# A change to a kernel

A Trainium2 kernel in raw Bass. Each change is traced through the code before it is run; then its result is given, and at the end why.

## The inputs

From the reference program:

~~~python
D_MODEL = 1024
BATCH = 1
SEQ = 256
DEPTH = 1
HEAD_DIM = 64
ROPE_THETA = 10000.0
NORM_EPS = 1e-6
NEG_INF = -1e30
NSA_HEADS = 8
NSA_KV_HEADS = 2
NSA_GROUP = NSA_HEADS // NSA_KV_HEADS
CMP_BLOCK = 32
CMP_STRIDE = 16
SLC_BLOCK = 64
SLC_TOPN = 16
WINDOW = 512
SLC_QBLOCK = 64
WIN_QBLOCK = 128
DSA_HEADS = 8
DSA_KV_RANK = 128
IDX_HEADS = 8
IDX_DIM = 64
DSA_TOPK = 256
DSA_QBLOCK = 128
PEER_HEADS = 8
PEER_KEYS = 128
PEER_EXPERTS = PEER_KEYS * PEER_KEYS
PEER_KEY_DIM = 128
PEER_HALF = PEER_KEY_DIM // 2
PEER_TOPK = 16
PEER_CHUNK = 128
NSA_Q_DIM = NSA_HEADS * HEAD_DIM
NSA_KV_DIM = NSA_KV_HEADS * HEAD_DIM
DSA_Q_DIM = DSA_HEADS * HEAD_DIM
IDX_Q_DIM = IDX_HEADS * IDX_DIM
IN_SPLITS = (NSA_Q_DIM, NSA_KV_DIM, NSA_KV_DIM, NSA_KV_DIM, NSA_KV_DIM, NSA_KV_DIM, NSA_KV_DIM,
             3 * NSA_HEADS, DSA_Q_DIM, DSA_KV_RANK, IDX_Q_DIM, IDX_DIM, IDX_HEADS, 2 * D_MODEL)
D_IN = sum(IN_SPLITS)
kernel_name = "hybrid_nsa_dsa_peer_adaln_block"
def setup_inputs(seed: int = 0) -> dict:
    key = jax.random.key(seed)
    ks = jax.random.split(key, 24)
    L, D = DEPTH, D_MODEL
    nrm = lambda k, shape, std: jax.random.normal(k, shape, jnp.float32) * std
    gain = lambda k, shape: 1.0 + 0.05 * jax.random.normal(k, shape, jnp.float32)
    return {
        "x": nrm(ks[0], (BATCH, SEQ, D), 1.0),
        "c": nrm(ks[1], (BATCH, D), 1.0),
        "ada_w": nrm(ks[2], (L, D, 6 * D), 0.5 * D ** -0.5),
        "ada_b": nrm(ks[3], (L, 6 * D), 0.01),
        "norm1_g": gain(ks[4], (L, D)),
        "w_in": nrm(ks[5], (L, D, D_IN), D ** -0.5),
        "cmp_pos": nrm(ks[6], (L, CMP_BLOCK, HEAD_DIM), 0.1),
        "cmp_w1_k": nrm(ks[7], (L, CMP_BLOCK, HEAD_DIM, HEAD_DIM), (CMP_BLOCK * HEAD_DIM) ** -0.5),
        "cmp_w2_k": nrm(ks[8], (L, HEAD_DIM, HEAD_DIM), HEAD_DIM ** -0.5),
        "cmp_w1_v": nrm(ks[9], (L, CMP_BLOCK, HEAD_DIM, HEAD_DIM), (CMP_BLOCK * HEAD_DIM) ** -0.5),
        "cmp_w2_v": nrm(ks[10], (L, HEAD_DIM, HEAD_DIM), HEAD_DIM ** -0.5),
        "kv_norm_g": gain(ks[11], (L, DSA_KV_RANK)),
        "w_uk": nrm(ks[12], (L, DSA_KV_RANK, HEAD_DIM), DSA_KV_RANK ** -0.5),
        "w_uv": nrm(ks[13], (L, DSA_KV_RANK, HEAD_DIM), DSA_KV_RANK ** -0.5),
        "w_br_nsa": nrm(ks[14], (L, NSA_Q_DIM, D), NSA_Q_DIM ** -0.5),
        "w_br_dsa": nrm(ks[15], (L, DSA_Q_DIM, D), DSA_Q_DIM ** -0.5),
        "w_out": nrm(ks[16], (L, D, D), D ** -0.5),
        "norm2_g": gain(ks[17], (L, D)),
        "peer_wq": nrm(ks[18], (L, D, PEER_HEADS * PEER_KEY_DIM), D ** -0.5),
        "peer_subkeys": nrm(ks[19], (L, PEER_HEADS, 2, PEER_KEYS, PEER_HALF), PEER_HALF ** -0.5),
        "peer_u": nrm(ks[20], (L, PEER_EXPERTS, D), D ** -0.5),
        "peer_v": nrm(ks[21], (L, PEER_EXPERTS, D), 0.5),
        "final_g": gain(ks[22], (D,)),
    }
def setup_inputs(seed=0):
    import zlib
    import numpy as np
    out = dict(_drawn_inputs(seed))
    spreads = {}
    factors = {'ada_b': 4.758,
     'norm1_g': 4.893,
     'cmp_pos': 7.117,
     'cmp_w1_k': 3.693,
     'cmp_w2_k': 3.697,
     'kv_norm_g': 8.0,
     'norm2_g': 3.009}
    for name, (base, spread) in spreads.items():
        noise = np.random.default_rng([zlib.crc32(name.encode()), seed]).standard_normal(out[name].shape)
        drawn = base * np.exp(spread * noise) if base else spread * noise
        out[name] = jnp.asarray(drawn.astype(out[name].dtype))
    for name, factor in factors.items():
        out[name] = (out[name] * factor).astype(out[name].dtype)
    return out
~~~

## The kernel

This version passes the check below. Parts that the changes do not touch are left out, as marked.

~~~python
from contextlib import ExitStack
import concourse.bass as bass
import numpy as np
from concourse import mybir
F32 = mybir.dt.float32
F32R = mybir.dt.float32r
I32 = mybir.dt.int32
U32 = mybir.dt.uint32
ALU = mybir.AluOpType
ACT = mybir.ActivationFunctionType
AX = mybir.AxisListType
P = 128
D = 1024
KT = D // P
T = 256
TT = T // P
DH = 64
HALF = DH // 2
HEADS = 8
# ... lines 20 to 23 left out
NCMP = T // CMP_STEP - 1
TOPK_DSA = min(256, T // 4)
KEYS = 128
# ... lines 27 to 46 left out
for _n, _w in (("c", KT), ("ada_b", 6 * KT), ("g1", KT), ("g2", KT), ("gf", KT), ("kvg", 1)):
    PAR[_n] = (_at, _at + _w)
    _at += _w
# ... lines 50 to 63 stand in the diff
WCOLS = KT * 512
QI, QD, QN = 0, 8, 16
# ... lines 66 to 71 left out
        c, tt = ROPES[r]
# ... lines 73 to 78 left out
    for tt in range(TT):
        jobs.append(("ckv", tt))
    for tt in range(TT):
# ... lines 82 to 86 left out
BRANCHES = (("slc", QN, KS, 1), ("win", QN, KW, 2), ("dsa", QD, KD, None))
UNITS = [(b, tt, hp) for tt in range(TT) for b in range(3) for hp in range(HEADS // 2)]
# ... lines 89 to 101 stand in the diff
OLD = [max((i for i in range(g) if SLOT[i] == SLOT[g]), default=None) for g in range(STEPS)]
SHARE = 6
ON_DVE = [v for v in range(FIRST_STEPS) if v % SHARE == SHARE // 2]
ON_PE = [v for v in range(STEPS) if v not in ON_DVE]
# ... lines 106 to 113 stand in the diff
    with ExitStack() as ctx:
        def sb(name, cols, parts=P, dt=F32):
# ... lines 116 to 124 left out
        mod = sb("mod", 6 * KT)
        scale1 = sb("scale1", KT)
        scale2 = sb("scale2", KT)
        silu = sb("silu", 3 * KT)
        ones = sb("ones", P)
# ... lines 130 to 138 left out
        def param(name):
            return par[:, PAR[name][0]:PAR[name][1]]
# ... lines 141 to 146 left out
        hT = tiles(arena[:, at:at + KT * T], KT)
# ... lines 148 to 151 left out
        q2T = tiles(arena[:, at + D:at + 2 * D], KT)
        sq2 = tiles(arena[:, at + 2 * D:at + 3 * D], KT)
        g2diag = arena[:, at:at + D]
        h2row = [extra[:, 11 * D:12 * D], arena[:, at + 3 * D:at + 4 * D]]
# ... lines 156 to 164 left out
        gates = [tiles(arena[:, at + tt * 16 * P:at + (tt + 1) * 16 * P], 16) for tt in range(TT)]
        sub = [arena[:, at + tt * 2048:at + (tt + 1) * 2048].rearrange("p (s n) -> p s n", n=KEYS) for tt in range(TT)]
# ... lines 167 to 173 left out
        rope_a = scr[:, 1088:1600]
        rope_b = scr[:, 1600:2112]
# ... lines 176 to 194 left out
        h2 = hT
# ... lines 196 to 201 left out
        skT = arena[:, 3 * WCOLS - D:3 * WCOLS]
# ... lines 203 to 221 left out
        weight = tk[:, at + STEPS:at + 2 * STEPS]
# ... lines 223 to 238 left out
        o_nsa = [ring[:, 3072 + i * 512:3072 + (i + 1) * 512] for i in range(2)]
        o_dsa = [rope_a, rope_b]
# ... lines 241 to 247 stand in the diff
        w1_in, w2_in, out_done = sem("w1_in"), sem("w2_in"), sem("out_done")
        w_in = [sem(f"w_in{s}") for s in range(WSLOTS)]
# ... lines 250 to 254 left out
        root_ready, h_ready, ada_done = sem("root_ready"), sem("h_ready"), sem("ada_done")
        ada_first, ada_summed, x_scaled = sem("ada_first"), sem("ada_summed"), sem("x_scaled")
        z_done, z_read, zv_ready, zk_ready = sem("z_done"), sem("z_read"), sem("zv_ready"), sem("zk_ready")
# ... lines 258 to 261 left out
        blk_ready, hid_done, hid_in, tanh_done = sem("blk_ready"), sem("hid_done"), sem("hid_in"), sem("tanh_done")
# ... lines 263 to 267 left out
        fill_done, fill_out = sem("fill_done"), sem("fill_out")
        o_ready, ot_done, ot_ready = sem("o_ready"), sem("ot_done"), sem("ot_ready")
        gates_ready, br_done, merged_ready = sem("gates_ready"), sem("br_done"), sem("merged_ready")
        mo_done, x1_ready, sq2_ready = sem("mo_done"), sem("x1_ready"), sem("sq2_ready")
        ssq2_ready, root2_ready, h2_ready = sem("ssq2_ready"), sem("root2_ready"), sem("h2_ready")
        h2_scaled = sem("h2_scaled")
        q2_done, q2_ready, sub_done, sub_ready = sem("q2_done"), sem("q2_ready"), sem("sub_done"), sem("sub_ready")
        top_ready, gate_exp, eid_ready = sem("top_ready"), sem("gate_exp"), sem("eid_ready")
        h2row_done, x1row_done, x1row_out = sem("h2row_done"), sem("x1row_done"), sem("x1row_out")
        h2row_out = sem("h2row_out")
        g2diag_ready, g2row_done, g2row_out = sem("g2diag_ready"), sem("g2row_done"), sem("g2row_out")
        g2_ready = sem("g2_ready")
# ... lines 280 to 282 left out
        def chunk(eng, kind, m):
            n = CHUNK_NO[kind, m]
            eng.wait_ge(w_in[SLOT_OF[n]], 16 * (USE_OF[n] + 1))
            return wslot[SLOT_OF[n]]
        def piece(eng, kind, m, j=0):
            n = LATE_NO[kind, m, j]
            eng.wait_ge(late_in[n % LSLOTS], 16 * (n // LSLOTS + 1))
# ... lines 290 to 297 stand in the diff
        def _(sp):
            sp.dma_start(par[:, :], A["par"]).then_inc(par_in, 16)
            sp.dma_start(x3, A["x"].rearrange("(k p) t -> p k t", p=P)).then_inc(x_in, 16)
            for n, (kind, m) in enumerate(LOADS):
                if BEFORE[n] is not None:
                    old, i = LOADS[BEFORE[n]]
                    sp.wait_ge(*{"ada": (ada_summed, i + 1), "win": (z_done, 2 * i + 2), "gate": (fill_done, 4 * i + 4)}[old])
# ... lines 305 to 310 left out
                sp.dma_start(dst, src).then_inc(w_in[SLOT_OF[n]], 16)
# ... lines 312 to 326 stand in the diff
            for n in range(TT + 1):
                sp.wait_ge(y_ready, n + 1)
                tt, half = (0, slice(0, D)) if n == 0 else (1, slice((n - 1) * 512, n * 512))
                sp.dma_start(out[tt * P:(tt + 1) * P, half], x2[tt][:, half]).then_inc(out_done, 16)
            sp.wait_ge(out_done, 16 * (TT + 1))
        @block.tensor
        def _(pe):
            def ada(m):
                pe.wait_ge(ada_summed, m + 1)
                if m < 4:
                    for c in range(4):
                        for i in range(2):
                            last = nc.tensor.matmul(B[7][:, 4 * m + c:4 * m + c + 1], ada_part[m % 2][i][:, c * P:(c + 1) * P],
                                                    ones[:, 0:1], start=(i == 0), stop=(i == 1))
# ... lines 341 to 347 stand in the diff
                for k in range(KT):
                    pe.wait_ge(ready, k + 1)
                    last = nc.tensor.matmul(B[bank][:, 0:T], ones[:, :], src[:, k, :], start=(k == 0), stop=(k == KT - 1))
# ... lines 351 to 355 left out
            def project(c, pos):
                w = chunk(pe, "win", c)[:, 0:KT * CHUNK_COLS[c]].rearrange("p (k n) -> p k n", k=KT)
                for tt in range(TT):
                    n = 2 * pos + tt
                    if pos in (2, 3):
                        pe.wait_ge(z_read, n - 3)
# ... lines 362 to 369 left out
            def job(n):
# ... lines 371 to 387 left out
                else:
                    tt, = what
# ... lines 390 to 395 stand in the diff
            for n in range(0, 4):
# ... lines 397 to 404 left out
            pe.wait_ge(w2_in, 48)
# ... lines 406 to 411 stand in the diff
                for l in range(CMP_LEN // 2):
                    last = nc.tensor.matmul(B[7][0:DH, 320 + 64 * v:320 + 64 * v + 2 * NCMP], w1[:, l, :], blk[:, v, l, :],
                                            start=(l == 0), stop=(l == CMP_LEN // 2 - 1))
            last.then_inc(hid_done, 1)
            for n in range(first_qn, len(JOBS)):
                job(n)
            for q in range(8):
                tt, hp = divmod(q, 4)
                ns = (tt + 1) * P
# ... lines 421 to 441 stand in the diff
            gate(1)
            pe.wait_ge(cmpkv_ready, 2)
            pe.wait_ge(relu_done, 8)
            for tt in range(TT):
                for h in range(HEADS):
# ... lines 447 to 450 left out
            for tt in range(TT):
                pe.wait_ge(pc_ready, tt + 1)
                nc.tensor.transpose(B[2 + tt][0:HEADS * NCMP, 0:P], pc[:, tt, :], ident).then_inc(pct_done, 1)
# ... lines 454 to 513 left out
            def branch(tt, m):
# ... lines 515 to 525 left out
                last.then_inc(br_done, 1)
            def mix_out(tt, m):
# ... lines 528 to 531 left out
                for k in range(KT):
# ... lines 533 to 543 stand in the diff
                    pe.wait_ge(q2_ready, KT * tt + m - 1)
                for k in range(KT):
                    if m == 0:
                        pe.wait_ge(h2_ready, KT * tt + k + 1)
# ... lines 548 to 563 stand in the diff
                return last
# ... lines 565 to 572 left out
                last.then_inc(v_used, 1)
# ... lines 574 to 598 stand in the diff
                if g - 1 in PE_NO:
                    value_step(g - 1)
                if g - BEHIND - 2 in UNIT_AT:
                    unit_transposes(UNIT_AT[g - BEHIND - 2])
                if g - 2 * BEHIND - 2 in UNIT_AT:
                    unit_output(UNIT_AT[g - 2 * BEHIND - 2])
                if g == AT_OT:
                    turn_outputs(1)
                if AT_BR <= g < AT_BR + 2 * KT and (g - AT_BR) % 2 == 0:
                    branch(1, (g - AT_BR) // 2)
# ... lines 609 to 630 stand in the diff
                    for half in range(2):
                        last = nc.tensor.matmul(B[half][:, :], ones[:, :], g2diag[:, half * 512:(half + 1) * 512],
# ... lines 633 to 635 left out
        def _(pool):
            for g in range(STEPS):
                if g in (0, 4):
# ... lines 639 to 648 stand in the diff
                elif old is not None:
                    pool.wait_ge(v_added, DVE_NO[old] + 1)
# ... lines 651 to 653 left out
        def _(act):
            steps = [0]
            def link(ins):
                steps[0] += 1
                ins.then_inc(act_step, 1)
                act.wait_ge(act_step, steps[0])
# ... lines 660 to 664 left out
            nc.scalar.activation(silu[:, KT:2 * KT], param("c"), ACT.Exp, scale=-1.0).then_inc(cexp, 1)
# ... lines 666 to 668 left out
            def ada_start(m):
                w = chunk(act, "ada", m).rearrange("p (k n) -> p k n", k=KT)
                if m >= 2:
                    act.wait_ge(ada_done, m - 1)
# ... lines 673 to 678 left out
            nc.scalar.activation(rstd[:, :], B[0][:, 0:T], ACT.Sqrt, bias=eps[:, 0:1], scale=1.0 / D).then_inc(root_ready, 1)
            for m in range(1, 4):
                ada_start(m)
            for k in range(KT):
                act.wait_ge(x_scaled, k + 1)
                nc.scalar.activation(hT[:, k, :], hT[:, k, :], ACT.Identity, bias=mod[:, k:k + 1]).then_inc(h_ready, 1)
# ... lines 685 to 703 left out
            for tt in range(TT):
                act.wait_ge(z_done, 4 + tt + 1)
                nc.scalar.activation(zv[:, tt, :], B[tt][:, :], ACT.Copy).then_inc(zv_ready, 1)
# ... lines 707 to 712 left out
            for n in range(8, len(JOBS)):
# ... lines 714 to 734 stand in the diff
                nc.scalar.activation(pc[:, tt, :], pc[:, tt, :], ACT.Exp, scale=DH ** -0.5).then_inc(cexp_done, 1)
            gate_copy(2)
            for tt in range(TT):
                act.wait_ge(pct_done, tt + 1)
                nc.scalar.activation(pcT[tt][0:HEADS * NCMP, :], B[2 + tt][0:HEADS * NCMP, 0:P], ACT.Copy).then_inc(pct_ready, 1)
# ... lines 740 to 748 left out
            def unit_pt(u):
# ... lines 750 to 753 left out
                nc.scalar.activation(pT[u % 2][:, 0:n], B[2 + u % 2][:, 0:n], ACT.Copy).then_inc(pt_ready, 1)
            def turn_copies(tt):
                for b in range(2):
                    act.wait_ge(ot_done, 2 * tt + b + 1)
                    nc.scalar.activation(oT[:, b, :, :], B[b][:, :].rearrange("p (k t) -> p k t", k=4), ACT.Copy).then_inc(ot_ready, 1)
# ... lines 759 to 762 left out
            def square2(tt, k):
                act.wait_ge(x1_ready, KT * tt + k + 1)
                nc.scalar.activation(sq2[:, k, :], x3[:, k, tt * P:(tt + 1) * P], ACT.Square).then_inc(sq2_ready, 1)
            def root2(tt):
                act.wait_ge(ssq2_ready, tt + 1)
                nc.scalar.activation(rstd[:, tt * P:(tt + 1) * P], B[2][:, 0:P], ACT.Sqrt, bias=eps[:, 0:1],
                                     scale=1.0 / D).then_inc(root2_ready, 1)
            def shift2(tt, k):
                h = h2[:, k, tt * P:(tt + 1) * P]
                act.wait_ge(h2_scaled, KT * tt + k + 1)
                nc.scalar.activation(h, h, ACT.Identity, bias=mod[:, 3 * KT + k:3 * KT + k + 1]).then_inc(h2_ready, 1)
# ... lines 774 to 789 stand in the diff
                if u >= 1:
                    unit_pt(u - 1)
                if u < EACH:
                    gate_copy(UNIT_GATE[u])
            act.wait_ge(fill_out, 16)
# ... lines 795 to 799 left out
                square2(0, k)
# ... lines 801 to 814 stand in the diff
                if v % BLOCK == 0:
                    act.wait_ge(w_ready, v // BLOCK + 1)
                if v in DVE_NO:
                    nc.scalar.activation(amount[:, v:v + 1], gel[:, v:v + 1], ACT.Copy, scale=weight[:, v:v + 1]).then_inc(amount_ready, 1)
                    return
                link(nc.scalar.activation(amount[:, v:v + 1], gel[:, v:v + 1], ACT.Copy, scale=weight[:, v:v + 1]))
# ... lines 821 to 823 left out
                nc.scalar.activation(diag[i % DIAGS], ident, ACT.Identity, scale=amount[:, v:v + 1]).then_inc(diag_ready, 1)
# ... lines 825 to 831 stand in the diff
                if g - BEHIND in UNIT_AT:
                    unit_exp(UNIT_AT[g - BEHIND])
                if g - 2 * BEHIND - 2 in UNIT_AT:
                    unit_pt(UNIT_AT[g - 2 * BEHIND - 2])
# ... lines 836 to 839 left out
                if AT_OUT <= g - BEHIND < AT_OUT + 2 * KT and (g - BEHIND - AT_OUT) % 2 == 0:
                    square2(1, (g - BEHIND - AT_OUT) // 2)
                if g == AT_SSQ + BEHIND:
                    root2(1)
                if g == AT_SSQ + BEHIND + 2:
                    for k in range(KT):
# ... lines 846 to 853 stand in the diff
                    for tt in range(TT):
                        act.wait_ge(x1row_done, tt + 1)
                        nc.scalar.activation(x1row[tt], BB[tt][:, :], ACT.Copy).then_inc(x1row_out, 1)
                if g == AT_G2ROW - 1:
                    act.wait_ge(g2_ready, 1)
                    for k in range(KT):
                        nc.scalar.activation(g2diag[:, k * P:(k + 1) * P], ident, ACT.Identity,
                                             scale=mod[:, 5 * KT + k:5 * KT + k + 1]).then_inc(g2diag_ready, 1)
                if g == AT_G2ROW + 1:
                    act.wait_ge(g2row_done, 1)
                    nc.scalar.activation(g2row, BB[0][:, :], ACT.Copy).then_inc(g2row_out, 1)
# ... lines 865 to 874 left out
        def _(dve):
            steps = [0]
            V = nc.vector
            def link(ins):
                steps[0] += 1
                ins.then_inc(dve_step, 1)
                dve.wait_ge(dve_step, steps[0])
            V.memset(eps[:, :], EPS)
            V.memset(ones[:, :], 1.0).then_inc(const_set, 1)
            dve.wait_ge(cexp, 1)
            link(V.tensor_scalar(silu[:, KT:2 * KT], silu[:, KT:2 * KT], 1.0, None, ALU.add))
            link(V.reciprocal(silu[:, 2 * KT:3 * KT], silu[:, KT:2 * KT]))
# ... lines 887 to 899 stand in the diff
                    dve.wait_ge(dve_step, summed[m, k - 2])
                if k < 2:
                    ins = V.tensor_scalar(acc, w, silu[:, k:k + 1], None, ALU.mult)
                else:
                    ins = V.scalar_tensor_tensor(acc, w, silu[:, k:k + 1], acc, ALU.mult, ALU.add)
                ins.then_inc(dve_step, 1)
                steps[0] += 1
                summed[m, k] = steps[0]
                if k == KT - 1:
                    dve.wait_ge(dve_step, steps[0])
                    V.tensor_tensor(ada_buffer(m, 0), ada_buffer(m, 0), acc, ALU.add).then_inc(ada_summed, 1)
            def ada_rest(m):
# ... lines 912 to 923 left out
                ins.then_inc(ada_summed, 1)
# ... lines 925 to 930 left out
            dve.wait_ge(ada_done, 4)
            link(V.tensor_tensor(mod[:, 0:2 * KT], B[7][:, 0:2 * KT], param("ada_b")[:, 0:2 * KT], ALU.add))
            link(V.tensor_scalar(scale1[:, :], mod[:, KT:2 * KT], 1.0, None, ALU.add))
            link(V.tensor_tensor(scale1[:, :], scale1[:, :], param("g1"), ALU.mult))
            for k in range(KT):
                V.scalar_tensor_tensor(hT[:, k, :], x3[:, k, :], scale1[:, k:k + 1], rstd[:, :], ALU.mult, ALU.mult).then_inc(x_scaled, 1)
            def rope(r):
# ... lines 938 to 960 left out
                else:
                    last.then_inc(z_read, 1)
                    read[0] += 1
                    dve.wait_ge(z_read, read[0])
                if r >= 2:
                    dve.wait_ge(job_done, 1 + max(j for j, w in enumerate(JOBS) if w[0] == "rope" and w[1] == r - 2))
                V.tensor_tensor(rq[r % 2][:, 0:cols], rope_a[:, 0:cols], rope_b[:, 0:cols], ALU.add).then_inc(roped, 1)
# ... lines 968 to 1040 left out
            rows = HEADS * NCMP
# ... lines 1042 to 1044 left out
            for tt in range(TT):
                dve.wait_ge(cs_done, tt + 1)
                s = pc[:, tt, :].rearrange("p (h n) -> p h n", h=HEADS)
                add = table("cmp_add").rearrange("p (a n) -> p a n", a=TT)[:, tt, :].unsqueeze(1).to_broadcast([P, HEADS, NCMP])
# ... lines 1049 to 1066 left out
            def finish(g):
# ... lines 1068 to 1073 left out
                if b == 2:
                    V.tensor_tensor(o_dsa[tt].rearrange("p (h f) -> p h f", h=HEADS), o,
                                    r.unsqueeze(2).to_broadcast([P, HEADS, DH]), ALU.mult).then_inc(o_read, 1)
                    dve.wait_ge(o_read, g + 1)
                else:
                    link(V.tensor_tensor(r, r, gate3[:, tt, :, BRANCHES[b][3]], ALU.mult))
                    V.tensor_tensor(otmp.rearrange("p (h f) -> p h f", h=HEADS), o,
                                    r.unsqueeze(2).to_broadcast([P, HEADS, DH]), ALU.mult).then_inc(o_read, 1)
# ... lines 1082 to 1110 left out
            def merge(tt, i):
                dve.wait_ge(br_done, KT * tt + 2 * i + 2)
# ... lines 1113 to 1116 left out
                V.tensor_tensor(hT[:, 2 * i:2 * i + 2, tt * P:(tt + 1) * P], both[:, :, 0, :], both[:, :, 1, :],
                                ALU.add).then_inc(merged_ready, 1)
                dve.wait_ge(merged_ready, 4 * tt + i + 1)
            def residual(tt, m):
                dve.wait_ge(mo_done, KT * tt + m + 1)
                x = x3[:, m, tt * P:(tt + 1) * P]
                V.scalar_tensor_tensor(x, B[m % 2][:, 0:P], mod[:, 2 * KT + m:2 * KT + m + 1], x, ALU.mult, ALU.add).then_inc(x1_ready, 1)
# ... lines 1124 to 1130 left out
            for u in range(EACH):
# ... lines 1132 to 1134 left out
                for m, k in UNIT_ADA[u]:
                    ada_step(m, k)
                if u >= 6 and (u - 6) % 4 == 0:
# ... lines 1138 to 1147 stand in the diff
                select(1, 2 * i + 1)
                merge(0, i)
# ... lines 1150 to 1164 left out
            def next8of(values, indices, works):
# ... lines 1166 to 1168 left out
                    dve.wait_ge(dve_step, done[i])
                    last = mark(V.max_index(indices[i][:, 8:16], values[i][:, 8:16], works[i]))
# ... lines 1171 to 1177 stand in the diff
                next8of([vals[:, i, :] for i in range(2)], [idx[:, i, :] for i in range(2)], iwork)
                V.tensor_copy(idxf[:, 1, :], idx[:, 1, :])
                link(V.tensor_scalar(idxf[:, 0, :], idx[:, 0, :], float(KEYS), None, ALU.mult))
# ... lines 1181 to 1189 left out
            def pairs_best(b):
                best8of([cand[:, 0, :]], [top], [place], [cwork])
                next8of([top], [place], [cwork])
                V.tensor_tensor(weight[:, b * BLOCK:(b + 1) * BLOCK], top, top[:, 0:1].to_broadcast([P, TOPK]),
                                ALU.subtract).then_inc(top_ready, 1)
# ... lines 1195 to 1204 left out
            def expert_sums(b, lo, hi):
# ... lines 1206 to 1208 left out
                V.tensor_copy(expert[:, b * BLOCK + lo:b * BLOCK + hi], eid[:, lo:hi]).then_inc(eid_ready, 1)
                dve.wait_ge(eid_ready, b + 2 if b else 1 + lo // 4)
            def normalize(b):
                w = weight[:, b * BLOCK:(b + 1) * BLOCK]
                dve.wait_ge(gate_exp, b + 1)
# ... lines 1214 to 1216 left out
            def dot(g):
                if g % FIRST_HALF == 0:
                    dve.wait_ge(h2row_out, g // FIRST_HALF + 1)
                dve.wait_ge(uv_in[SLOT[g]], 16 * (USE[g] + 1))
                row = uv_slot[SLOT[g]][:, 0:D]
                V.tensor_tensor_reduce(out=row, in0=row, in1=h2row[g // FIRST_HALF], scale=1.0, scalar=0.0,
                                       op0=ALU.mult, op1=ALU.add, accum_out=dots[:, g:g + 1]).then_inc(u_used, 1)
# ... lines 1224 to 1229 left out
            def value_sum(v):
# ... lines 1231 to 1235 left out
                else:
                    dve.wait_ge(v_added, i)
                    V.scalar_tensor_tensor(e_sum, row, amount[:, v:v + 1], e_sum, ALU.mult, ALU.add).then_inc(v_added, 1)
# ... lines 1239 to 1247 left out
            for g in range(STEPS):
# ... lines 1249 to 1271 left out
                if g - 3 * BEHIND - 2 in UNIT_AT and UNIT_AT[g - 3 * BEHIND - 2] % 4 == 3:
                    finish(UNIT_AT[g - 3 * BEHIND - 2] // 4)
                    if UNIT_AT[g - 3 * BEHIND - 2] == len(UNITS) - 1:
                        heads_done(1)
                if AT_BR <= g - 2 - BEHIND < AT_BR + 2 * KT and (g - 2 - BEHIND - AT_BR) % 4 == 0:
                    merge(1, (g - 2 - BEHIND - AT_BR) // 4)
                if AT_OUT <= g - BEHIND < AT_OUT + 2 * KT and (g - BEHIND - AT_OUT) % 2 == 0:
# ... lines 1279 to 1291 stand in the diff
                    dve.wait_ge(g2row_out, 1)
                    dve.wait_ge(x1row_out, TT)
                    link(V.tensor_tensor(x2[0], acc[0][:, :], e_sum, ALU.add))
                    link(V.tensor_tensor(x2[0], x2[0], g2row, ALU.mult))
                    V.tensor_tensor(x2[0], x2[0], x1row[0], ALU.add).then_inc(x2_ready, 1)
# ... lines 1297 to 1300 left out
            for lo, hi in ((0, 512), (512, D)):
                link(V.tensor_tensor(x2[1][:, lo:hi], acc[1][:, lo:hi], g2row[:, lo:hi], ALU.mult))
                V.tensor_tensor(x2[1][:, lo:hi], x2[1][:, lo:hi], x1row[1][:, lo:hi], ALU.add).then_inc(x2_ready, 1)
            dve.wait_ge(sq3_ready, 3)
            V.tensor_tensor(ssum[:, 3:4], ssum[:, 1:2], ssum[:, 2:3], ALU.add).then_inc(sq3_ready, 1)
# ... lines 1306 to 1330 left out
    source = {"br": lambda m, j: tiles(w_br[j], slice(0, D // 2), slice(256 * m, 256 * (m + 1))),
              "out": lambda m, j: tiles(w_out, every, slice(P * m, P * (m + 1))),
              "wq": lambda m, j: tiles(peer_wq, every, slice(P * m, P * (m + 1))),
              "ada": lambda m, j: tiles(ada_w, slice(256 * j, 256 * (j + 1)), slice(512 * m, 512 * (m + 1)))}
# ... lines 1335 to 1378 left out
~~~

## The check

Each version is built for the chip and then run in the instruction-level simulator with its race detector on. The run must end, and the outputs must be finite and agree with the reference within bounds. A version can fail by a data race, a semaphore race, a deadlock, NaN or inf, wrong values, a read of memory that it has not written, or a refusal by the build. The simulator fills memory that was never written with NaN and refuses most reads of bytes that still belong to an earlier tile. The race detector takes semaphore waits and drains, with what follows from them, as order. Queue order serves between TensorE's matmuls and transposes, except in the row-tile case below; on another engine it does not order a compute instruction's write after an earlier compute instruction's read, whatever the distance. It also counts as data races, when nothing orders them, two engines on one PSUM bank and 32-partition quadrant, reads included; two matmuls from different row tiles of one tiling mode into one bank and quadrant; and two Pool instructions in which different Q7 cores both read or both write the same 16 partitions, the cores being counted from each operand's start partition. A wait on an engine's compute instruction covers its earlier compute instructions. Most reads of SBUF or PSUM bytes last written under another tensor's name are refused, padding included.

## Change 1, to the kernel above

~~~diff
--- before.py
+++ after.py
@@ -50,14 +50,14 @@
 PAR_W = _at
 LOADS = [("ada", m) for m in range(4)] + [("win", m) for m in range(len(CHUNKS))]
 LOADS += [("gate", 0), ("ada", 4), ("gate", 1), ("ada", 5), ("ada", 6), ("gate", 2), ("ada", 7), ("ada", 8),
-          ("gate", 3), ("ada", 9)]
+          ("gate", 3), ("ada", 9), ("ada", 10), ("ada", 11)]
 LOADS += [(kind, m) for kind in ("br", "out", "wq") for m in range(2)]
 WSLOTS = 6
 LATE = [("br", q, b) for q in range(4) for b in range(2)] + [("out", m, 0) for m in range(KT)] + [("wq", m, 0) for m in range(KT)]
-LATE += [("ada", m, j) for m in (10, 11) for j in range(4)]
 LATE_NO = {c: n for n, c in enumerate(LATE)}
 LSLOTS = 4
-SLOT_OF = [n % WSLOTS for n in range(len(LOADS))]
+POST_SLOT = {("br", 0): 3, ("br", 1): 4, ("out", 0): 5, ("out", 1): 2, ("wq", 0): 1, ("wq", 1): 0}
+SLOT_OF = [POST_SLOT[c] if c in POST_SLOT else n % WSLOTS for n, c in enumerate(LOADS)]
 USE_OF = [SLOT_OF[:n].count(SLOT_OF[n]) for n in range(len(LOADS))]
 BEFORE = [max((i for i in range(n) if SLOT_OF[i] == SLOT_OF[n]), default=None) for n in range(len(LOADS))]
 CHUNK_NO = {c: n for n, c in enumerate(LOADS)}
@@ -89,13 +89,15 @@
 GROUPS = len(UNITS) // 4
 EACH = len(UNITS) // TT
 UNIT_GATE = [4 + u if u < EACH else None for u in range(len(UNITS))]
-UNIT_ADA = [[(4 + u // 2, 4 * (u % 2) + k) for k in range(4)] if u < EACH else [] for u in range(len(UNITS))]
+ADA_STEPS = [(m, k) for m in range(4, 12) for k in range(KT)]
+UNIT_ADA = [ADA_STEPS[u * 64 // EACH:(u + 1) * 64 // EACH] if u < EACH else [] for u in range(len(UNITS))]
+ADA_AT = {u + 2: m for u in range(EACH) for m, k in UNIT_ADA[u] if k == KT - 1}
 BLOCK = TOPK
 BLOCKS = TT * HEADS
 STEPS = BLOCKS * BLOCK
 FIRST_STEPS = STEPS // TT
 DIAGS = 8
-MORE, MOST = 56, 146
+MORE, MOST = 56, 119
 SLOT = [g % 7 if g < MORE else (7, 8, 0, 1, 2, 3, 4, 5, 6)[(g - MORE) % 9] if g < MOST else
         (9, 10, 7, 8, 0, 1, 2, 3, 4, 5, 6)[(g - MOST) % 11] for g in range(STEPS)]
 USE = [SLOT[:g].count(SLOT[g]) for g in range(STEPS)]
@@ -106,8 +108,8 @@
 PE_NO = {v: i for i, v in enumerate(ON_PE)}
 DVE_NO = {v: i for i, v in enumerate(ON_DVE)}
 UNIT_AT = {2 + 3 * i: EACH + i for i in range(EACH)}
-AT_OT, AT_BR, AT_OUT, AT_SSQ, AT_WQ, AT_SUB, AT_H2ROW = 47, 51, 69, 88, 94, 112, 113
-AT_X1ROW, AT_ADA, AT_G2ROW, AT_OUT0 = 117, 116, 138, 143
+AT_OT, AT_BR, AT_OUT, AT_SSQ, AT_WQ, AT_H2ROW = 47, 51, 69, 88, 94, 113
+AT_X1ROW, AT_G2ROW, AT_OUT0 = 117, 128, 143
 BEHIND = 3
 FIRST_HALF = STEPS // TT
 def build(nc, A, out):
@@ -241,7 +243,7 @@
         BB = [ctx.enter_context(nc.psum_tensor(f"banks{i}", [P, 1024], F32)) for i in range(4)]
         B = [BB[i // 2][:, (i % 2) * 512:(i % 2 + 1) * 512] for i in range(8)]
         acc = [BB[3], BB[2]]
-        score_bank = [[B[4], B[5], B[6], B[7]], [B[0], B[1], B[2], B[3]]]
+        score_bank = [[BB[2], BB[3]], [BB[1], BB[2]]]
         merge_bank = [[B[4], B[5]], [B[2], B[3]]]
         o_bank = [B[4], B[5], B[4], B[5], B[4], B[5]]
         par_in, x_in, tab_in, sk_in = sem("par_in"), sem("x_in"), sem("tab_in"), sem("sk_in")
@@ -290,8 +292,6 @@
             return late[n % LSLOTS]
         ada_part = [ada_sum[0:4], [ring[:, 2048 + i * 512:2048 + (i + 1) * 512] for i in range(4)]]
         def ada_buffer(m, parity):
-            if m >= 10:
-                return (rope_a, rope_b)[parity]
             return ada_sum[5] if parity else (ada_sum[4], rq[1])[m % 2]
         block = ctx.enter_context(nc.Block())
         @block.sync
@@ -312,15 +312,14 @@
                 if n == CHUNK_NO["win", 1]:
                     sp.dma_start(w1k, A["cmp_w1_k"]).then_inc(w1_in, 16)
                     sp.dma_start(w1v, A["cmp_w1_v"]).then_inc(w1_in, 16)
-            sp.wait_ge(br_done, KT)
+            sp.wait_ge(mo_done, KT)
             sp.dma_start(skT, A["subkeys"]).then_inc(sk_in, 16)
             sp.wait_ge(q2_done, KT)
             sp.wait_ge(u_used, 24)
             for n in range(len(LATE)):
                 if n >= LSLOTS:
                     old, m, j = LATE[n - LSLOTS]
-                    sp.wait_ge(*{"br": (br_done, KT + 2 * m + 2), "out": (mo_done, KT + m + 1), "wq": (q2_done, KT + m + 1),
-                                 "ada": (ada_summed, m + 1)}[old])
+                    sp.wait_ge(*{"br": (br_done, KT + 2 * m + 2), "out": (mo_done, KT + m + 1), "wq": (q2_done, KT + m + 1)}[old])
                 sp.dma_start(late[n % LSLOTS], A["w_late"][n]).then_inc(late_in[n % LSLOTS], 16)
             sp.wait_ge(ot_ready, 2 * TT)
             sp.dma_start(gfrow, A["gf"]).then_inc(gf_in, 16)
@@ -341,7 +340,7 @@
                     last.then_inc(ada_done, 1)
                     return
                 for c in range(4):
-                    last = nc.tensor.matmul(B[7 if m < 10 else 3][:, 4 * m + c:4 * m + c + 1], ada_buffer(m, 0)[:, c * P:(c + 1) * P],
+                    last = nc.tensor.matmul(B[7][:, 4 * m + c:4 * m + c + 1], ada_buffer(m, 0)[:, c * P:(c + 1) * P],
                                             ones[:, 0:1], start=True, stop=True)
                 last.then_inc(ada_done, 1)
             def square_sum(bank, src, ready, done):
@@ -390,6 +389,14 @@
                     pe.wait_ge(job_out, n - 1)
                     last = nc.tensor.matmul(bank[:, 0:2 * DH], ckvT[:, tt * P:(tt + 1) * P], wukv, start=True, stop=True)
                 last.then_inc(job_done, 1)
+            def gate(m):
+                w = chunk(pe, "gate", m // 4).rearrange("p (k n) -> p k n", k=KT)
+                if m:
+                    pe.wait_ge(fill_out, m)
+                for k in range(KT):
+                    last = nc.tensor.matmul(B[6 if m else 3][:, 0:T], w[:, k, (m % 4) * P:(m % 4 + 1) * P], hT[:, k, :],
+                                            start=(k == 0), stop=(k == KT - 1))
+                last.then_inc(fill_done, 1)
             pe.wait_ge(tab_in, 16)
             project(0, 0)
             project(1, 1)
@@ -406,6 +413,8 @@
             first_qn = min(j for j, w in enumerate(JOBS) if w[0] == "rope" and w[1] == 8)
             for n in range(10, first_qn):
                 job(n)
+            pe.wait_ge(z_read, 6)
+            gate(0)
             pe.wait_ge(w1_in, 32)
             pe.wait_ge(blk_ready, 1)
             for v, w1 in enumerate((w1k, w1v)):
@@ -421,21 +430,14 @@
                 if q == 0:
                     pe.wait_ge(job_out, len(JOBS))
                     pe.wait_ge(z_read, 10 - 2)
+                if q == 3:
+                    pe.wait_ge(fill_out, 1)
                 if q >= 4:
                     pe.wait_ge(relu_done, q - 3)
                 for i in range(2):
                     last = nc.tensor.matmul(B[q % 4][:, i * ns:(i + 1) * ns], q_tile[tt][:, QI + 2 * hp + i, :],
                                             kT[:, KI, 0:ns], start=True, stop=True)
                 last.then_inc(logit_done, 1)
-            def gate(m):
-                w = chunk(pe, "gate", m // 4).rearrange("p (k n) -> p k n", k=KT)
-                if m:
-                    pe.wait_ge(fill_out, m)
-                for k in range(KT):
-                    last = nc.tensor.matmul(B[6][:, 0:T], w[:, k, (m % 4) * P:(m % 4 + 1) * P], hT[:, k, :],
-                                            start=(k == 0), stop=(k == KT - 1))
-                last.then_inc(fill_done, 1)
-            gate(0)
             pe.wait_ge(hid_ready, 1)
             nc.tensor.matmul(B[7][0:DH, P:P + 2 * NCMP], w2kv[:, 0:DH], hid[:, 300:330], start=True, stop=True)
             nc.tensor.matmul(B[7][0:HEADS * NCMP, T:T + DH], hidrep, w2kv[:, DH:2 * DH], start=True, stop=True).then_inc(cmpkv_done, 1)
@@ -533,11 +535,11 @@
                     last = nc.tensor.matmul(B[m % 2][:, 0:P], w[:, k, :], hT[:, k, tt * P:(tt + 1) * P],
                                             start=(k == 0), stop=(k == KT - 1))
                 last.then_inc(mo_done, 1)
-            def square_sum2(tt):
-                for k in range(KT):
-                    pe.wait_ge(sq2_ready, KT * tt + k + 1)
-                    last = nc.tensor.matmul(B[2][:, 0:P], ones[:, :], sq2[:, k, :], start=(k == 0), stop=(k == KT - 1))
-                last.then_inc(ssq2_ready, 1)
+            def square_sum2(tt, k):
+                pe.wait_ge(sq2_ready, KT * tt + k + 1)
+                last = nc.tensor.matmul(B[2][:, 0:P], ones[:, :], sq2[:, k, :], start=(k == 0), stop=(k == KT - 1))
+                if k == KT - 1:
+                    last.then_inc(ssq2_ready, 1)
             def query(tt, m):
                 w = columns("wq", tt, m)
                 if m >= 2:
@@ -548,16 +550,16 @@
                     last = nc.tensor.matmul(B[m % 2][:, 0:P], w[:, k, :], h2[:, k, tt * P:(tt + 1) * P],
                                             start=(k == 0), stop=(k == KT - 1))
                 last.then_inc(q2_done, 1)
-            def key_scores(tt):
-                pe.wait_ge(q2_ready, KT * (tt + 1))
+            def head_scores(tt, h):
+                pe.wait_ge(q2_ready, KT * tt + h + 1)
                 pe.wait_ge(sk_in, 16)
-                for n in range(4):
-                    hq, c = divmod(n, 2)
-                    for i in range(4):
-                        h = 4 * hq + i
-                        last = nc.tensor.matmul(score_bank[tt][n][:, i * KEYS:(i + 1) * KEYS], q2T[c * DH:(c + 1) * DH, h, :],
-                                                skT[c * DH:(c + 1) * DH, h * KEYS:(h + 1) * KEYS], start=True, stop=True)
-                    last.then_inc(sub_done, 1)
+                if h >= 2:
+                    pe.wait_ge(sub_ready, HEADS * tt + h - 1)
+                for c in range(2):
+                    last = nc.tensor.matmul(score_bank[tt][h % 2][:, c * 512:c * 512 + KEYS],
+                                            q2T[c * DH:(c + 1) * DH, h, :], skT[c * DH:(c + 1) * DH, h * KEYS:(h + 1) * KEYS],
+                                            start=True, stop=True)
+                last.then_inc(sub_done, 1)
             def rows(dst, src, tt):
                 for k in range(KT):
                     last = nc.tensor.transpose(dst[:, k * P:(k + 1) * P], src[:, k, tt * P:(tt + 1) * P], ident)
@@ -574,25 +576,31 @@
             for u in range(EACH + 2):
                 if u < EACH:
                     unit_scores(u)
-                    if u >= 3 and u % 2:
-                        ada(4 + (u - 3) // 2)
+                if u in ADA_AT:
+                    ada(ADA_AT[u])
+                if u < EACH:
                     gate(UNIT_GATE[u])
                 if 0 <= u - 1 < EACH:
                     unit_transposes(u - 1)
                 if u >= 2:
                     unit_output(u - 2)
-            ada(9)
             turn_outputs(0)
             for m in range(KT):
                 branch(0, m)
             for m in range(KT):
                 mix_out(0, m)
-            square_sum2(0)
-            for m in range(KT):
-                query(0, m)
-            key_scores(0)
-            rows(BB[1], h2, 0).then_inc(h2row_done, 1)
-            pe.wait_ge(sub_ready, 4)
+                if m >= 3:
+                    square_sum2(0, m - 3)
+            for k in range(KT - 3, KT):
+                square_sum2(0, k)
+            for m in range(KT + 1):
+                if m < KT:
+                    query(0, m)
+                if m:
+                    head_scores(0, m - 1)
+                if m == 3:
+                    rows(BB[1], h2, 0).then_inc(h2row_done, 1)
+            pe.wait_ge(sub_ready, HEADS)
             for g in range(STEPS + 1):
                 if g in UNIT_AT:
                     unit_scores(UNIT_AT[g])
@@ -609,22 +617,20 @@
                 if AT_OUT <= g < AT_OUT + 2 * KT and (g - AT_OUT) % 2 == 0:
                     mix_out(1, (g - AT_OUT) // 2)
                 if g == AT_SSQ:
-                    square_sum2(1)
+                    for k in range(KT):
+                        square_sum2(1, k)
                 if AT_WQ <= g < AT_WQ + 2 * KT and (g - AT_WQ) % 2 == 0:
                     query(1, (g - AT_WQ) // 2)
-                if g == AT_SUB:
-                    key_scores(1)
+                if AT_WQ <= g - BEHIND - 1 < AT_WQ + 2 * KT and (g - BEHIND - 1 - AT_WQ) % 2 == 0:
+                    head_scores(1, (g - BEHIND - 1 - AT_WQ) // 2)
                 if g == AT_H2ROW:
-                    rows(BB[2], h2, 1).then_inc(h2row_done, 1)
+                    pe.wait_ge(q2_ready, TT * KT)
+                    rows(BB[0], h2, 1).then_inc(h2row_done, 1)
                 if g == AT_X1ROW:
-                    pe.wait_ge(sub_ready, 8)
+                    pe.wait_ge(h2row_out, TT)
+                    pe.wait_ge(sub_ready, TT * HEADS)
                     for tt in range(TT):
                         rows(BB[tt], x3, tt).then_inc(x1row_done, 1)
-                if g == AT_ADA + KT + 1:
-                    pe.wait_ge(x1row_out, TT)
-                    ada(10)
-                if g == AT_G2ROW - 3:
-                    ada(11)
                 if g == AT_G2ROW:
                     pe.wait_ge(g2diag_ready, KT)
                     pe.wait_ge(x1row_out, 1)
@@ -639,10 +645,12 @@
                     pool.wait_ge(eid_ready, 1 + g // 4)
                 elif g % BLOCK == 0:
                     pool.wait_ge(eid_ready, g // BLOCK + 2)
+                if g == 5:
+                    pool.wait_ge(q2_done, 4)
                 if g == MORE:
                     pool.wait_ge(ot_done, 2 * TT)
                 if g == MOST:
-                    pool.wait_ge(ada_summed, 12)
+                    pool.wait_ge(q2_done, TT * KT)
                 old = OLD[g]
                 if old in PE_NO:
                     pool.wait_ge(v_used, PE_NO[old] + 1)
@@ -714,21 +722,21 @@
                 job_copy(n)
             act.wait_ge(zk_ready, 2)
             nc.scalar.activation(ssig.rearrange("p (a n) -> p a n", a=TT), zk[:, :, 0:24], ACT.Exp, scale=-1.0).then_inc(gexp, 1)
+            def gate_copy(m):
+                act.wait_ge(fill_done, m + 1)
+                for tt in range(TT):
+                    last = nc.scalar.activation(gates[tt][:, m, :], B[6 if m else 3][:, tt * P:(tt + 1) * P], ACT.Copy)
+                last.then_inc(fill_out, 1)
+            act.wait_ge(hid_done, 1)
+            gate_copy(0)
             for q in range(8):
                 ns = (q // 4 + 1) * P
                 act.wait_ge(logit_done, q + 1)
                 if q >= 2:
                     act.wait_ge(relu_used, q - 1)
                 nc.scalar.activation(relu[q % 2][:, 0:2 * ns], B[q % 4][:, 0:2 * ns], ACT.Relu, scale=DH ** -0.5).then_inc(relu_done, 1)
-            def gate_copy(m):
-                act.wait_ge(fill_done, m + 1)
-                for tt in range(TT):
-                    last = nc.scalar.activation(gates[tt][:, m, :], B[6][:, tt * P:(tt + 1) * P], ACT.Copy)
-                last.then_inc(fill_out, 1)
             act.wait_ge(hid_in, 1)
             nc.scalar.activation(hid[:, 120:180], hid[:, 120:180], ACT.Tanh, scale=float(np.sqrt(2.0 / np.pi))).then_inc(tanh_done, 1)
-            act.wait_ge(hid_done, 1)
-            gate_copy(0)
             gate_copy(1)
             for tt in range(TT):
                 act.wait_ge(cs_in, tt + 1)
@@ -774,16 +782,18 @@
             def query_copy(tt, m):
                 act.wait_ge(q2_done, KT * tt + m + 1)
                 nc.scalar.activation(q2T[:, m, :], B[m % 2][:, 0:P], ACT.Copy).then_inc(q2_ready, 1)
-            def key_copies(tt):
-                for n in range(4):
-                    hq, c = divmod(n, 2)
-                    act.wait_ge(sub_done, 4 * tt + n + 1)
-                    nc.scalar.activation(sub[tt].rearrange("p (h c) n -> p h c n", c=2)[:, 4 * hq:4 * hq + 4, c, :],
-                                         score_bank[tt][n][:, :].rearrange("p (s n) -> p s n", s=4),
-                                         ACT.Copy).then_inc(sub_ready, 1)
+            def head_copy(tt, h):
+                act.wait_ge(sub_done, HEADS * tt + h + 1)
+                nc.scalar.activation(sub[tt][:, 2 * h:2 * h + 2, :],
+                                     score_bank[tt][h % 2][:, :].rearrange("p (c n) -> p c n", c=2)[:, :, 0:KEYS],
+                                     ACT.Copy).then_inc(sub_ready, 1)
             def h2row_copy(tt):
                 act.wait_ge(h2row_done, tt + 1)
-                nc.scalar.activation(h2row[tt], BB[1 + tt][:, :], ACT.Copy).then_inc(h2row_out, 1)
+                nc.scalar.activation(h2row[tt], BB[1 - tt][:, :], ACT.Copy).then_inc(h2row_out, 1)
+            def gate_exponent(b):
+                act.wait_ge(top_ready, b + 1)
+                w = weight[:, b * BLOCK:(b + 1) * BLOCK]
+                nc.scalar.activation(w, w, ACT.Exp).then_inc(gate_exp, 1)
             for u in range(EACH + 1):
                 if u < EACH:
                     unit_exp(u)
@@ -801,14 +811,15 @@
             root2(0)
             for k in range(KT):
                 shift2(0, k)
-            for m in range(KT):
-                query_copy(0, m)
-            key_copies(0)
-            h2row_copy(0)
-            def gate_exponent(b):
-                act.wait_ge(top_ready, b + 1)
-                w = weight[:, b * BLOCK:(b + 1) * BLOCK]
-                nc.scalar.activation(w, w, ACT.Exp).then_inc(gate_exp, 1)
+            for m in range(KT + 1):
+                if m < KT:
+                    query_copy(0, m)
+                if m:
+                    head_copy(0, m - 1)
+                if m == 3:
+                    h2row_copy(0)
+                if m == 5:
+                    gate_exponent(0)
             def diagonal(v):
                 act.wait_ge(u_used, v + 1)
                 link(nc.scalar.activation(gel[:, v:v + 1], dots[:, v:v + 1], ACT.Gelu))
@@ -825,7 +836,6 @@
             def out_square(n, tt, lo, hi):
                 act.wait_ge(x2_ready, n + 1)
                 nc.scalar.activation(square[:, lo:hi], x2[tt][:, lo:hi], ACT.Square, accum_out=ssum[:, n:n + 1]).then_inc(sq3_ready, 1)
-            gate_exponent(0)
             for g in range(STEPS):
                 b, i = divmod(g, BLOCK)
                 diagonal(g)
@@ -846,8 +856,8 @@
                         shift2(1, k)
                 if AT_WQ <= g - BEHIND < AT_WQ + 2 * KT and (g - BEHIND - AT_WQ) % 2 == 0:
                     query_copy(1, (g - BEHIND - AT_WQ) // 2)
-                if g == AT_SUB + BEHIND:
-                    key_copies(1)
+                if AT_WQ <= g - 2 * BEHIND - 1 < AT_WQ + 2 * KT and (g - 2 * BEHIND - 1 - AT_WQ) % 2 == 0:
+                    head_copy(1, (g - 2 * BEHIND - 1 - AT_WQ) // 2)
                 if g == AT_H2ROW + BEHIND:
                     h2row_copy(1)
                 if g == AT_X1ROW + BEHIND:
@@ -887,13 +897,10 @@
             V.tensor_tensor(silu[:, 0:KT], silu[:, 2 * KT:3 * KT], param("c"), ALU.mult).then_inc(silu_ready, 1)
             summed = {}
             def ada_step(m, k):
-                if m >= 10:
-                    w = piece(dve, "ada", m, k // 2)[:, (k % 2) * 512:(k % 2 + 1) * 512]
-                else:
-                    w = chunk(dve, "ada", m).rearrange("p (k n) -> p k n", k=KT)[:, k, :]
+                w = chunk(dve, "ada", m).rearrange("p (k n) -> p k n", k=KT)[:, k, :]
                 acc = ada_buffer(m, k % 2)
                 if m >= 6 and k == 0:
-                    dve.wait_ge(ada_done, m if m == 11 else m - 1)
+                    dve.wait_ge(ada_done, m - 1)
                 if m >= 5 and k == 1:
                     dve.wait_ge(ada_summed, m)
                 if k >= 2:
@@ -1138,10 +1145,11 @@
                     finish((u - 6) // 4)
             finish(2)
             heads_done(0)
-            dve.wait_ge(ada_done, 10)
-            link(V.tensor_tensor(mod[:, 2 * KT:5 * KT], B[7][:, 2 * KT:5 * KT], param("ada_b")[:, 2 * KT:5 * KT], ALU.add))
+            dve.wait_ge(ada_done, 12)
+            link(V.tensor_tensor(mod[:, 2 * KT:6 * KT], B[7][:, 2 * KT:6 * KT], param("ada_b")[:, 2 * KT:6 * KT], ALU.add))
             link(V.tensor_scalar(scale2[:, :], mod[:, 4 * KT:5 * KT], 1.0, None, ALU.add))
-            link(V.tensor_tensor(scale2[:, :], scale2[:, :], param("g2"), ALU.mult))
+            V.tensor_tensor(scale2[:, :], scale2[:, :], param("g2"), ALU.mult).then_inc(g2_ready, 1)
+            dve.wait_ge(g2_ready, 1)
             dve.wait_ge(fill_done, 16)
             for i in range(4):
                 select(1, 2 * i)
@@ -1171,7 +1179,7 @@
                 dve.wait_ge(dve_step, last)
             def halves_first(b):
                 tt, h = divmod(b, HEADS)
-                dve.wait_ge(sub_ready, 4 * tt + 2 * (h // 4) + 2)
+                dve.wait_ge(sub_ready, HEADS * tt + h + 1)
                 best8of([sub[tt][:, 2 * h + i, :] for i in range(2)], [vals[:, i, :] for i in range(2)],
                         [idx[:, i, :] for i in range(2)], iwork)
             def halves_second(b):
@@ -1279,13 +1287,6 @@
                     residual(1, (g - BEHIND - AT_OUT) // 2)
                 if g == AT_SSQ + BEHIND + 2:
                     norm2(1)
-                if AT_ADA <= g < AT_ADA + KT:
-                    ada_step(10, g - AT_ADA)
-                if AT_ADA + KT + 3 <= g < AT_ADA + 2 * KT + 3:
-                    ada_step(11, g - AT_ADA - KT - 3)
-                if g == AT_G2ROW - 2:
-                    dve.wait_ge(ada_done, 12)
-                    V.tensor_tensor(mod[:, 5 * KT:6 * KT], B[3][:, 5 * KT:6 * KT], param("ada_b")[:, 5 * KT:6 * KT], ALU.add).then_inc(g2_ready, 1)
                 if g == AT_OUT0:
                     dve.wait_ge(v_used, FIRST_HALF - len(ON_DVE))
                     dve.wait_ge(v_added, len(ON_DVE))
~~~

### Trace

1. Inventory, in diff order.
- LOADS gains ("ada",10) and ("ada",11). LATE loses its ada pieces. POST_SLOT pins br, out and wq to slots 3,4,5,2,1,0.
- UNIT_ADA spreads 64 steps over 12 units, and ADA_AT is new. MOST goes from 146 to 119. AT_SUB and AT_ADA go, and AT_G2ROW goes from 138 to 128.
- score_bank becomes BB pairs. ada_buffer loses its rope buffers.
- The SP wait for skT becomes mo_done. The ada entry leaves the late dict.
- ada(m) always writes B[7].
- gate(0) moves earlier, into B[3], with a new wait at q==3.
- square_sum2 is split per k. key_scores becomes head_scores, and sub_done/sub_ready count per head.
- The PE unit loop, the tt=0 tail and the main loop follow. h2 rows for tt=1 go to BB[0].
- Pool gets q2_done 4 at g==5 and q2_done 16 at MOST.
- ACT gets an early gate_copy(0), head_copy, an h2row bank change and gate_exponent(0) at m==5.
- DVE gets one ada path, mod 2KT:6KT in one add, g2_ready on scale2, and a per-head sub_ready wait.

2. Load slots. The five z pairs (`z_read, 10 - 2`) fit five win chunks. Then gate0 is n=9, ada9 18, ada10 19, ada11 20, br0 21, wq1 26. Slots: ada10→1 after ada6 (n=13), ada11→2 after gate2 (n=14). br0→3 after ada7, br1→4 after ada8, out0→5 after gate3, out1→2 after ada11, wq0→1 after ada10, wq1→0 after ada9. Every predecessor is ada or gate, so the dict lookup has its key and each wait covers the last reader: `ada_summed, i + 1` or `fill_done, 4 * i + 4`.

3. Does skT land on live weights? skT is the last D columns of 3*WCOLS, which reads as the tail of slot 2, now out1. `sp.wait_ge(mo_done, KT)` comes after mix_out(0,7), the last reader. The wait moved with the occupant.

4. Unit ada steps. Boundaries u*64//12 are 0,5,10,16,21,26,32,37,42,48,53,58,64. The k==7 indices 7,15,...,63 fall in u=1,2,4,5,7,8,10,11, so ADA_AT = {3:4, 4:5, 6:6, 7:7, 9:8, 10:9, 12:10, 13:11}. The keys are unique and all inside range(14), so no ada is lost.

5. Can DVE and PE deadlock there? ada 6 k=0 is index 16, in DVE u=3, and waits ada_done 5, which is ada(4) at PE u=3. Index 24 in u=4 waits for ada(5) at PE u=4. Index 56 in u=10 waits ada_done 10, which is ada(9) at PE u=10. PE issues it after unit_scores(u) and before gate(4+u). Printed DVE work after the steps is finish at u=6 and 10, whose results serve unit_output, issued later on PE. The hidden lines 1132-1134 stand before the steps of the same u, so they do not wait behind those. ada(11) at PE u=13 needs ada_summed 12, finished at DVE u=11, and finish(2) needs PE u=13. No cycle in the printed lines.

6. Buffers. The parity 0 buffer alternates ada_sum[4] and rq[1]. Step (m,0) waits ada_done m-1, so ada(m-2) has read it. Parity 1 waits ada_summed m. For m=11: ada_done 10 covers ada(9), the reader of rq[1]. B[7] columns 16..47 hold m=4..11. start=True clears bits, not data (the Trainium skill on PSUM), so earlier columns survive. DVE reads after ada_done 12, and PE next writes BB[3] in head_scores(0,1), which follows residuals that need mod.

7. gate(0) in B[3]. z4 and z5 are read by ACT from B[0] and B[1], and z_read excludes them. Thus z_read 6 means z7 has been read, matching B[3] for n=7 if placement is cyclic. The bank lines 362-369 and the job banks are left out. q=3 writes B[3] only after fill_out 1. ACT does gate_copy(0) after all job copies and hid_done 1, and PE issues hid before those jobs. No cycle. Whether gates column 0 aliases something live in the relu phase is not printed; the hid_done guard has moved along with the copy.

8. Interleaved sums. square_sum2(0,m-3) follows mix_out(0,m) and needs only residual(0,m-3), whose mo_done is already issued. Its group lies in B[2] while mix_out uses B[0]/B[1], so no first_mm clears it. For tt=1 all k run at g=88, after squares that follow mix_out by 3.

9. head_scores row tiles. c=0 contracts partitions 0-63 and c=1 64-127: different row tiles, a PSUM conflict if they share a bank. Column c*512 puts them in separate banks of a BB pair, and each bank always sees the same row tile. Head h+2 reuses the pair after sub_ready h+1 (`HEADS * tt + h - 1` with the new h), so head h has been copied. The rearrange takes [:, :, 0:128], all written, into sub rows 2h and 2h+1.

10. tt=0 tail. PE: q0; q1,hs0; q2,hs1; q3,hs2,rows; q4... ACT: qc0; qc1,hc0; qc2,hc1; qc3,hc2,h2row. hs2 needs q2_ready 3 and sub_ready 1, both earlier on ACT. gate_exponent(0) at m==5 needs top_ready 1, for which DVE needs sub_ready 1 from ACT m=1. The prelude lines 1239-1247 are hidden; even if block 1 were included, sub_ready 2 comes at m=2. rows writes BB[1], whose B[2] was read by root2 before h2_ready.

11. Does an early gather overwrite wq? eid_ready now follows only head 0, so wq0 and wq1 may still be read. Pool waits q2_done 4 before g=5, freeing wq0 in slot 1. The uv_slot layout is hidden. Five 2D slots fit extra before h2row at 11D, two more fill one 4096-column weight slot, and four late pieces another. With late behind `q2_done, KT` matching wq1 in slot 0, the guards agree, though the mapping cannot be proved here.

12. tt=1. Query m at PE 94+2m, its copy at ACT 97+2m, head at PE 98+2m, head copy at ACT 101+2m. head_scores(1,h) needs the copy of h-2 at ACT 97+2h, which needs PE 94+2h: acyclic. The banks are 2-5; root2(1) read B[2] at g=91 and acc[1] starts after 128, behind `sub_ready, TT * HEADS` at 117. rows into BB[0] waits q2_ready 16, and x1 rows wait h2row_out 2.

13. Ring and g2. (119-56)%9=0, so the slot rotation changes at a cycle start; q2_done 16 is past the last late reader. g2diag at ACT 127 waits g2_ready, incremented after the linked mod add, and DVE itself waits g2_ready 1 before norm2. g2row at 128 writes BB[0] after x1row_out 1. Its copy at ACT 129 follows u_used 130, so all first-half dots are done.

14. Weighing. No printed line gives a fault. The riskiest access is the gather into freed weight space while queries still run, closed by `pool.wait_ge(q2_done, 4)` as far as the layout can be inferred. Next is the B[3] gate, closed by z_read 6 and the q==3 wait. What remains is a data race through a hidden alias. The forecast is a pass.

Verdict before the run: it passes the check (chance of passing: 77 in 100).

### Result

The version passed the check. It also gave the right result on a Trainium2 chip.

## Why change 1 passed

A near version failed with a data race:

~~~text
PsumBankConflict: PSUM bank conflict (core 0): PE WRITE(banks2) and the earlier Activation READ(banks2) both use PSUM bank 4, partitions 0-31, and nothing orders them: the earlier instruction is Activation instruction #171 and engine PE is only synchronized with Activation instructions through #170.
Prior Instruction I-3739 : ACT Activation wait:S[sub_done]>=1 out=[dt.float32@arena_set+23040:[[32768, 128], [1, 256]]] in=[dt.float32@banks2_set:[[1024, 128], [512, 2], [1, 128]], 0, 1, 0] func=ActivationFunctionType.Copy  update:S[sub_ready]++1
[cut]
~~~

From that version to this one:

~~~diff
--- before.py
+++ after.py
@@ -554,6 +554,8 @@
                 pe.wait_ge(q2_ready, KT * tt + h + 1)
                 pe.wait_ge(sk_in, 16)
+                if h >= 2:
+                    pe.wait_ge(sub_ready, HEADS * tt + h - 1)
                 for c in range(2):
-                    last = nc.tensor.matmul(score_bank[tt][h // 4][:, c * 512 + (h % 4) * KEYS:c * 512 + (h % 4 + 1) * KEYS],
+                    last = nc.tensor.matmul(score_bank[tt][h % 2][:, c * 512:c * 512 + KEYS],
                                             q2T[c * DH:(c + 1) * DH, h, :], skT[c * DH:(c + 1) * DH, h * KEYS:(h + 1) * KEYS],
                                             start=True, stop=True)
@@ -784,5 +786,5 @@
                 act.wait_ge(sub_done, HEADS * tt + h + 1)
                 nc.scalar.activation(sub[tt][:, 2 * h:2 * h + 2, :],
-                                     score_bank[tt][h // 4][:, :].rearrange("p (c i n) -> p c i n", c=2, i=4)[:, :, h % 4, :],
+                                     score_bank[tt][h % 2][:, :].rearrange("p (c n) -> p c n", c=2)[:, :, 0:KEYS],
                                      ACT.Copy).then_inc(sub_ready, 1)
             def h2row_copy(tt):
~~~

The easiest place to break is the new interleaving of `head_scores` on PE with `head_copy` on ACT. At tt=0 PE can write head 1 while ACT still copies head 0, because head 1 waits, of ACT's work, only for `q2_ready` 2.

In the near version `score_bank[tt][h // 4]` put heads 0 to 3 in one BB pair, at different columns. The message shows this. The ACT read of `banks2`, bank 4, waits `sub_done` 1, so it is head 0's copy. PE is ordered only through Activation #170, likely the copy giving `q2_ready` 2. The PE write is likely head 1's matmul.

Disjoint columns do not help: the check and the Trainium skill's PSUM page forbid two engines on one bank and quadrant unordered.

Here `score_bank[tt][h % 2]` sends head 1 to the other pair. Head 2 returns to the first pair only after `pe.wait_ge(sub_ready, HEADS * tt + h - 1)`, which is 1 at tt=0: head 0 is copied. For tt=1 and h=2 it is 9. The copy uses the same `h % 2`. Column `c * 512` keeps the two row tiles, partitions 0-63 and 64-127, in separate banks.

The trace in hindsight. The forecast was right. Step 9 decided it, through the alternating pairs and the `sub_ready` wait; it never spells out that adjacent heads overlap, which the near version's message shows.

Step 7 is false in "PE issues hid before those jobs", said of all job copies. PE issues jobs 10 up to `first_qn` before hid, and only the jobs from `first_qn` on after it. There is still no cycle there.

Step 7's bank placement and gates alias, and step 11's layout of `uv_slot` and the late pieces, rested on left-out lines. The passing simulator run leaves no race reported there; the chip's right result agrees for the values but does not prove the layout. Step 10 also left lines of the DVE prelude unseen; the run ended, so no deadlock.

To carry over. When per-head matmuls are interleaved with another engine's copies, check the PSUM bank, not the columns, of each head against the copy still in flight, and count the wait that frees a bank before it is reused.
